# A change to a kernel

A Trainium2 kernel in raw Bass. Each change is traced through the code before it is run; then its result is given, and at the end why.

## The inputs

From the reference program:

~~~python
D_MODEL = 1024
BATCH = 1
SEQ = 256
DEPTH = 2
GRID_W = 64
CTX_LEN = 256
N_MIXERS = 4
HEAD_DIM = 64
ATTN_SCALE = HEAD_DIM ** -0.5
ROPE_THETA = 10000.0
NORM_EPS = 1e-6
Q_BLOCK = 128
N_MOD = 6
DA_HEADS = D_MODEL // (2 * HEAD_DIM)
NA_HEADS = D_MODEL // HEAD_DIM
NA_ROWS_MAX = 8
NA_COLS = 16
LRU_WIDTH = D_MODEL
LRU_BLOCK = 256
LRU_BLOCKS = LRU_WIDTH // LRU_BLOCK
LRU_CONV = 4
LRU_C = 8.0
GQA_Q_HEADS = D_MODEL // HEAD_DIM
GQA_KV_HEADS = GQA_Q_HEADS // 4
D_FF = 4 * D_MODEL
N_FOX = 6
N_DSA = 5
N_SB = 5
N_IDX_HEADS = 8
IDX_DIM = 64
TOPK_MAX = 256
N_MEM = 256
N_CA_HEADS = 4
CA_HEAD_DIM = 128
D_FF_2 = 2816
N_BRANCH = 3
HALF_STEP = 0.5
FGATE_BIAS_OFFSET = 3.0
FOX_W = N_FOX * HEAD_DIM
DSA_W = N_DSA * HEAD_DIM
SB_W = N_SB * HEAD_DIM
CA_W = N_CA_HEADS * CA_HEAD_DIM
IN_SPLITS = (3 * FOX_W, N_FOX, 3 * DSA_W, N_IDX_HEADS * IDX_DIM, IDX_DIM, N_IDX_HEADS, 3 * SB_W, N_BRANCH * D_MODEL)
_drawn_inputs = setup_inputs
def setup_inputs(seed=0):
    out = dict(first_inputs(seed))
    for name, value in second_inputs(seed + 1).items():
        if name != "x":
            out[name + "_2"] = value
    return out
def setup_inputs(seed=0):
    import zlib
    import numpy as np
    out = dict(_drawn_inputs(seed))
    spreads = {}
    factors = {'norm1_g': 6.374,
     'norm2_g': 3.005,
     'a_q_norm_g': 8.0,
     'a_k_norm_g': 8.0,
     'a_lambda_q1': 4.54,
     'a_lambda_k1': 5.833,
     'a_lambda_q2': 4.504,
     'a_lambda_k2': 5.464,
     'a_subln_g': 5.749,
     'b_q_norm_g': 8.0,
     'b_k_norm_g': 8.0,
     'b_rpb': 8.0,
     'ffn1_norm_2': 4.157,
     'mix_norm_2': 2.883,
     'b_fgate_2': 49.704,
     'ca_norm_2': 8.0,
     'mem_norm_2': 8.0,
     'ffn2_norm_2': 5.457,
     'final_norm_2': 7.895}
    for name, (base, spread) in spreads.items():
        noise = np.random.default_rng([zlib.crc32(name.encode()), seed]).standard_normal(out[name].shape)
        drawn = base * np.exp(spread * noise) if base else spread * noise
        out[name] = jnp.asarray(drawn.astype(out[name].dtype))
    for name, factor in factors.items():
        out[name] = (out[name] * factor).astype(out[name].dtype)
    return out
~~~

## The kernel

This version passes the check below. Parts that the changes do not touch are left out, as marked.

~~~python
import math
from contextlib import ExitStack
import numpy as np
import concourse.bass as bass
from concourse import mybir
F32 = mybir.dt.float32
F32R = mybir.dt.float32r
I32 = mybir.dt.int32
ALU = mybir.AluOpType
ACT = mybir.ActivationFunctionType
P = 128
D = 1024
KT = D // P
S = 256
CTX = slice(0, S)
LAT = slice(S, 2 * S)
ALL = slice(0, 2 * S)
DEPTH = 2
HEAD = 64
# ... lines 20 to 22 left out
N_MOD = 6
# ... lines 24 to 29 left out
NA_COLS, NA_ROWS_MAX = 16, 8
RPB_R, RPB_C = 2 * NA_ROWS_MAX - 1, 2 * NA_COLS - 1
N_FOX, N_DSA, N_SB, N_IDX = 6, 5, 5, 8
TOPK = min(256, S // 4)
FOX_W, DSA_W, SB_W = N_FOX * HEAD, N_DSA * HEAD, N_SB * HEAD
CA_HEADS, CA_W = 4, 512
# ... lines 36 to 39 left out
O_IK = O_IQ + N_IDX * HEAD
O_IW = O_IK + HEAD
# ... lines 42 to 48 left out
RING = 3
SPLIT = 2
# ... lines 51 to 96 left out
    tok = np.stack([p, p + P], 1)
# ... lines 98 to 108 left out
    half = HEAD // 2
# ... lines 110 to 117 left out
    def take(self, key):
        assert key not in self.where, key
        t = self.where[key] = self.n
        self.n += 1
        return self.banks[t % BANKS]
    def taken(self):
        return max(0, self.n - BANKS + 1)
    def nth(self, key):
        return self.where[key] + 1
# ... lines 127 to 137 left out
def units(kind):
    if kind == "diff":
        return [(h, t, 512 if t >= 2 else 256) for h in range(DA_HEADS) for t in (2, 3, 0, 1)]
    if kind == "near":
        return [(h, t, 512) for h in range(NA_HEADS) for t in range(2)]
    if kind == "mem":
        return [(h, t, 256) for h in range(CA_HEADS) for t in range(2)]
    return [(h, t, P * (t + 1)) for h in range(N_FOX if kind == "fox" else N_DSA) for t in range(2)]
# ... lines 146 to 151 stand in the diff
    return n if QK_MOD <= n <= MOD_BLOCKS else None
HEAD_NORM_STEPS = 4 * DA_HEADS + 9
def program(nc, I, out):
    ctx = ExitStack()
    with ctx:
# ... lines 157 to 159 left out
        def over(name, shape, at, dt=F32):
# ... lines 161 to 171 left out
        XT = place("XT", [P, KT, 2 * S])
        HTh = place("HTh", [P, KT, 2 * S], F32R)
        HTl = place("HTl", [P, KT, 2 * S], F32R)
        HTf = over("HTf", [P, KT, 2 * S], where["HTh"])
        Oa = over("Oa", [P, KT, 2 * S], where["HTl"])
        BIG = place("BIG", [P, 14336])
# ... lines 178 to 186 left out
        MOD = place("MOD", [P, DEPTH, N_MOD * KT, 2])
# ... lines 188 to 192 left out
        RS = place("RS", [P, 2 * S])
        RM = place("RM", [P, S])
        XQ = place("XQ", [P, 2, 2 * S])
# ... lines 196 to 198 left out
        Lb = place("Lb", [P, 4, 512])
        Pb = place("Pb", [P, 6, 512])
        PT = place("PT", [P, 2, 512])
        TMP = place("TMP", [P, 2, 512])
        SQ = place("SQ", [P, 2, 512])
        RQ = place("RQ", [P, 2, 512])
# ... lines 205 to 209 left out
        nkeep = RQ[:, 1, :].rearrange("p (t k) -> p t k", k=S)
# ... lines 211 to 217 left out
        def C(name):
            a, n = CONST[name]
            return con[:, a:a + n]
        def big(at, tiles, width):
            return BIG[:, at:at + tiles * width].rearrange("p (t n) -> p t n", n=width)
# ... lines 223 to 231 left out
        bias = [BIG[:, 2048:4096], BIG[:, 12288:14336], HTf[:, 4:8, :], Oa[:, 4:8, :]]
        bias = [(x if c < 2 else x.rearrange("p a b -> p (a b)")).rearrange("p (t h k) -> p t h k", t=2, h=4)
                for c, x in enumerate(bias)]
        FQ, FK, FV = big(0, 3, S), big(768, 3, S), big(1536, 2, FOX_W)
        DQ, DK, DV = big(2304, 3, S), big(3072, 3, S), big(3840, 2, DSA_W)
        IQ, IK = big(4480, 4, S), big(5504, 1, S)
# ... lines 238 to 252 stand in the diff
        v_full, v_free = sem("v_full"), sem("v_free")
        A, V = Pool(pa, a_full, a_free), Pool(pv, v_full, v_free)
        w_ready = [sem(f"w_ready{i}") for i in range(RING)]
# ... lines 256 to 258 left out
        t_ready = sem("t_ready")
# ... lines 260 to 289 left out
        z_log = sem("z_log")
        z_one = sem("z_one")
        z_exp = sem("z_exp")
        z_att = sem("z_att")
# ... lines 294 to 299 left out
        def columns(w, c0, n, split=True):
            tiles = w.shape[0] // P
            block_of(tiles, n, (0, tiles, 0, n, P, w[:, c0:c0 + n].rearrange("(t p) n -> p t n", p=P)), split=split)
        def by_columns(w, c0, c1, n=256, split=True):
            for c in range(c0, c1, n):
                columns(w, c, n, split)
# ... lines 306 to 338 left out
        def second_weights(l):
# ... lines 340 to 343 left out
            for o in (O_DSA, O_SB):
# ... lines 345 to 349 left out
                if o == O_DSA:
                    by_columns(w, O_IQ, O_IK)
                    ik = w[:, O_IK:O_IW + N_IDX].rearrange("(t p) n -> p t n", p=P)
                    block_of(KT, P + N_IDX, (0, KT, 0, HEAD, P, ik[:, :, 0:HEAD]),
                             (0, KT, HEAD, HEAD + N_IDX, P, ik))
            by_columns(w, O_GATE, O_GATE + 3 * D)
            head_out(I["w_fox_out_2"][l], N_FOX)
# ... lines 357 to 364 stand in the diff
            first_weights(i)
        for l in range(DEPTH):
            second_weights(l)
# ... lines 368 to 370 left out
        def halves_of(i):
            _, tiles, width, parts = blocks[i]
# ... lines 373 to 382 left out
        def col(name, k, n=1):
            return cols[:, ROWS[name] + k:ROWS[name] + k + n]
# ... lines 385 to 387 left out
            return ([((("dsa", l), "qk"), j, x[:, t, :]) for j, (x, t) in enumerate(pair_tiles(DQ, DK))]
                    + [((("iq", l), "qk"), j, IQ[:, j, :]) for j in range(4)] + [(("ik", l), 0, IK[:, 0, :])])
# ... lines 390 to 405 left out
        for name, key in (("norm1", "norm1_g"), ("norm2", "norm2_g"), ("bmod", "b_mod"), ("ffn1", "ffn1_norm_2"),
                          ("mix", "mix_norm_2"), ("ca", "ca_norm_2"), ("mem", "mem_norm_2"), ("ffn2", "ffn2_norm_2"),
                          ("c", "c"), ("subln", "a_subln_g")):
            put_rows(name, I[key].rearrange("l (k p) -> (l k) p", p=P))
        for name, key in (("cctx", "c_ctx"), ("final", "final_norm_2")):
            put_rows(name, I[key].rearrange("(k p) -> k p", p=P))
        for name, key in (("aq", "a_q_norm_g"), ("ak", "a_k_norm_g"), ("bq", "b_q_norm_g"), ("bk", "b_k_norm_g")):
# ... lines 413 to 421 left out
        def _(pe):
            seen = Seen()
            state = {"block": 0, "split": 0, "used": 0}
            def mm(o, lhsT, rhs, start, stop, full=None):
                m = nc.tensor.matmul(o, lhsT=lhsT, rhs=rhs, start=start, stop=stop)
                if full is not None:
                    m.then_inc(full, 1)
# ... lines 429 to 441 left out
            def split_slot():
                i, p = state["block"], state["split"]
                state["block"] += 1
                state["split"] += 1
                assert blocks[i][0]
                pe.wait_ge(w_split, 2 * (p + 1))
                return view(Wh[:, p % SPLIT, :], i), view(Wl[:, p % SPLIT, :], i)
# ... lines 449 to 454 left out
            def group3(pool, key, o, pairs, ready=False):
                if pool.taken():
                    pe.wait_ge(pool.free, pool.taken())
                bank = pool.take(key)
                for i, (a, b) in enumerate(pairs):
                    if ready:
                        pe.wait_ge(lo_ready, seen.more(lo_ready))
                    m = passes(o(bank), a, b, i == 0, i == len(pairs) - 1)
                m.then_inc(pool.full, 1)
            def group(pool, key, o, pairs):
                if pool.taken():
                    pe.wait_ge(pool.free, pool.taken())
                bank = pool.take(key)
                for i, (a, b, ready) in enumerate(pairs):
                    if ready is not None:
                        ready()
                    last = i == len(pairs) - 1
# ... lines 472 to 477 stand in the diff
                wh, wl = split_slot()
                tiles = wh.shape[1]
                def weight(k, c):
                    return wh[rows(k), k, c:c + P], wl[rows(k), k, c:c + P]
                if ready:
                    side_by_side([(pool, (key, n0 + j)) for j in range(len(offsets))], N, tiles,
                                 lambda k, j: weight(k, offsets[j]), x)
                else:
                    for j, c in enumerate(offsets):
                        group3(pool, (key, n0 + j), lambda b: b[:, 0:N], [(weight(k, c), x(k)) for k in range(tiles)])
                used(pool, (key, n0 + len(offsets) - 1))
            def side_by_side(keys, N, tiles, weight, x):
                banks = []
                for pool, key in keys:
                    if pool.taken():
                        pe.wait_ge(pool.free, pool.taken())
                    banks.append(pool.take(key))
                for k in range(tiles):
                    pe.wait_ge(lo_ready, seen.more(lo_ready))
                    for j, (pool, key) in enumerate(keys):
                        m = passes(banks[j][:, 0:N], weight(k, j), x(k), k == 0, k == tiles - 1)
                        if k == tiles - 1:
# ... lines 500 to 510 stand in the diff
                group(A, key, lambda b: b[:, 0:N],
                      [(C("ones")[:, 0:P], squares(k)[:, 0:N], lambda: pe.wait_ge(sq_ready, seen.more(sq_ready)))
                       for k in range(KT)])
            def turn_in(key, tok, tiles):
                for k in range(KT):
                    if V.taken():
                        pe.wait_ge(v_free, V.taken())
# ... lines 518 to 581 left out
            def sub(h):
                return slice(h % 2 * HEAD, h % 2 * HEAD + HEAD)
            def plain_scores(q, k):
                return lambda h, t, n, m: [(q[sub(h), h // 2, t * P:(t + 1) * P], k[sub(h), h // 2, 0:n])]
# ... lines 586 to 602 left out
                        def weight(k, f):
                            return wh[:, k, f * P:(f + 1) * P], wl[:, k, f * P:(f + 1) * P]
# ... lines 605 to 665 left out
            def ffn(l, which):
                tag = ("f", l, which)
                norm((tag, "n"), LAT)
                for j in range(FF2 // P):
                    wh, wl = split_slot()
                    keys = [(A, (tag, "g", j)), (V, (tag, "u", j))]
# ... lines 672 to 681 stand in the diff
                    if V.taken():
                        pe.wait_ge(v_free, V.taken())
                    b = V.take(((tag, "dn"), n))
                    for r in range(2):
                        wh, wl = split_slot()
# ... lines 687 to 696 left out
                        else:
                            m.then_inc(v_full, 1)
# ... lines 699 to 733 stand in the diff
                              [(IQ[sub(h), h // 2, t * P:(t + 1) * P], IK[sub(h), 0, 0:nk], None)])
                    if n == 6:
                        pe.wait_ge(f_ready, seen.more(f_ready))
                        if V.taken():
                            pe.wait_ge(v_free, V.taken())
# ... lines 739 to 743 left out
                def fox_scores(h, t, n, m):
                    q = slice(t * P, (t + 1) * P)
                    return [(FQ[sub(h), h // 2, q], FK[sub(h), h // 2, 0:n]),
                            (cumh[:, h, q], C("ones")[0:N_FOX, 0:n]),
# ... lines 748 to 797 stand in the diff
                          lambda h, t, n, m: [(CQ[:, h, t * P:(t + 1) * P], CK[:, h, 0:n])],
                          lambda h, t: CV[:, t, h * P:(h + 1) * P], P, lambda h: slice(0, P))
                pe.wait_ge(v_free, V.nth((("mem", l), "O", len(units("mem")) - 1)))
                for n in range(2):
# ... lines 802 to 804 left out
            for j in range(2):
                n = min(P, N_ROWS - j * P)
                if V.taken():
                    pe.wait_ge(v_free, V.taken())
# ... lines 809 to 832 left out
        def _(act):
            seen = Seen()
            steps = [0]
            def step(ins):
                steps[0] += 1
                ins.then_inc(act_step, 1)
                act.wait_ge(act_step, steps[0])
            qn_base = [0]
            prepared = [0]
            def prepare():
                p = prepared[0]
                if p == len(splits):
                    return
                prepared[0] += 1
                i = splits[p]
                act.wait_ge(w_ready[i % RING], loaded(i))
                if p >= SPLIT:
                    full, value = done[splits[p - SPLIT]]
                    act.wait_ge(full, value)
                for runs in halves_of(i):
                    for rows, a, b in runs:
                        ins = nc.scalar.activation(Wh[0:rows, p % SPLIT, a:b], ring[0:rows, i % RING, a:b], ACT.Copy)
                    ins.then_inc(w_hi, 1)
            def rounded(hi, t):
                act.wait_ge(t_ready, seen.more(t_ready))
                nc.scalar.activation(hi, t, ACT.Copy).then_inc(hi_ready, 1)
# ... lines 859 to 870 left out
            def log_exp_table():
                nc.scalar.preload_act_table_set("natural_log_exp_and_others")
            def inverse_root(root, mean, sums, count):
                nc.scalar.activation(root, sums, ACT.Ln, bias=C("eps"), scale=1.0 / count).then_inc(log_ready, 1)
# ... lines 875 to 881 stand in the diff
                inverse_root(root[:, 0:N], mean[:, 0:N], b[:, 0:N], D)
                if shift is not None:
                    for k in range(KT):
                        act.wait_ge(t_ready, seen.more(t_ready))
                        for half, w in halves(tcols):
# ... lines 887 to 895 stand in the diff
                act.wait_ge(a_full, A.nth(key))
                b = A.bank(key)
                nc.scalar.activation(dst, src(b), func, scale=scale).then_inc(a_free, 1)
            def next_modulation(n):
                if n < MOD_BLOCKS:
                    copy(("modr", 1, n), modtwo[:, n % 2, :], lambda b: b[0:2, 0:256])
                if n:
                    act.wait_ge(a_full, A.nth(("modt", 1, n - 1)))
                    b = A.bank(("modt", 1, n - 1))
                    for j in range(2):
                        t = 2 * (n - 1) + j
                        ins = nc.scalar.activation(MOD[:, 1, t, :], b[:, 2 * j:2 * j + 2], ACT.Identity,
                                                   bias=col("bmod", N_MOD * KT + t))
                    ins.then_inc(a_free, 1)
            def attention(tag, kind, todo, scale, also=lambda i: None):
# ... lines 911 to 924 left out
            def first_layer(i):
# ... lines 926 to 990 left out
                for c in range(FF1 // P // CHUNK + 1):
                    if c < FF1 // P // CHUNK:
                        if c >= 2:
                            act.wait_ge(v_full, V.nth((("dn", i, c - 2), KT - 1)))
# ... lines 995 to 999 left out
                    if c:
                        for half in range(2):
                            if c == FF1 // P // CHUNK and i == 0:
                                square_block(("dn", i, c - 1), half, 4, ALL)
                            else:
# ... lines 1005 to 1011 stand in the diff
                    if j >= 2:
                        act.wait_ge(v_free, V.nth((tag, "u", j - 2)))
                    nc.scalar.activation(XQ[:, j % 2, 0:S], b[:, 0:S], ACT.Silu).then_inc(a_free, 1)
                    prepare()
                    act.wait_ge(v_free, V.nth((tag, "u", j)))
                    nc.scalar.activation(HID2h[:, j, :], TMP[:, j % 2, 0:S], ACT.Copy).then_inc(hi_ready, 1)
# ... lines 1018 to 1020 left out
            def pairs_of(key, dst, scale=lambda j: 1.0, func=ACT.Copy):
                for j, x in enumerate(dst):
                    copy((key, j), x, lambda b: b[:, 0:S], scale(j), func)
                    if j % 2:
                        prepare()
            def section_values(key, dst, cut_):
# ... lines 1027 to 1030 left out
                for t in range(2):
# ... lines 1032 to 1035 left out
                        nc.scalar.activation(fga[:, t, :], b[:, cut_ + n:cut_ + n + N_FOX], ACT.Copy)
                    nc.scalar.activation(dst[:, t, 256:], b[:, cut_:cut_ + n], ACT.Copy).then_inc(a_free, 1)
                prepare()
# ... lines 1039 to 1045 stand in the diff
                    nc.scalar.activation(C("cos"), C("cos"), ACT.Sin).then_inc(rope_ok, 1)
                pairs_of(("fqk", l), [x[:, j, :] for x in (FQ, FK) for j in range(3)], lambda j: SCALE if j < 3 else 1.0)
                section_values(("fv", l), FV, 256 - N_FOX - 128)
# ... lines 1049 to 1062 left out
                for n in range(12):
# ... lines 1064 to 1066 left out
                    for t, h in index_steps(n):
# ... lines 1068 to 1070 left out
                        if i >= 2:
                            act.wait_ge(ix_used, seen_ix + i - 1)
                        nc.scalar.activation(TMP[:, i % 2, 0:nk], b[:, 0:nk], ACT.Relu).then_inc(a_free, 1)
# ... lines 1074 to 1108 stand in the diff
            nc.scalar.dma_start(con[:, P:], I["pack"][:, P:]).then_inc(const_in, 16)
            for at, name in ((0, "ctx"), (2, "x")):
                nc.scalar.dma_start(xtok[:, at:at + 2, :], I[name][0].rearrange("(t p) d -> p t d", p=P)).then_inc(tok_in, 16)
            act.wait_ge(const_in, 16)
            act.wait_ge(v_free, V.nth(("rows", 1)))
            nc.scalar.activation(cT[:, :, 0], col("c", 0, KT), ACT.Silu).then_inc(c_ready, 1)
            nc.scalar.activation(cT[:, :, 1], col("cctx", 0, KT), ACT.Silu).then_inc(c_ready, 1)
            act.wait_ge(lam_p, seen.more(lam_p))
            nc.scalar.activation(lamt[:, 2:4], lamt[:, 0:2], ACT.Exp).then_inc(lam_e, 1)
# ... lines 1118 to 1135 left out
        def _(dve):
# ... lines 1137 to 1139 left out
            def step(ins):
                steps[0] += 1
                ins.then_inc(dve_step, 1)
                dve.wait_ge(dve_step, steps[0])
            def halves(tcols):
                return [(LAT, 0)] if tcols == LAT else [(CTX, 1), (LAT, 0)]
            def copy_in(key, dst, src, lo=None):
                dve.wait_ge(v_full, V.nth(key))
                b = V.bank(key)
                ins = v.tensor_copy(dst, src(b))
                if lo is not None:
                    step(ins)
                    ins = v.tensor_tensor(lo, src(b), dst.bitcast(F32), ALU.subtract)
                ins.then_inc(v_free, 1)
            prepared = [0]
            def prepare():
                p = prepared[0]
                if p == len(splits):
                    return
                prepared[0] += 1
                i = splits[p]
                for half, runs in enumerate(halves_of(i)):
                    dve.wait_ge(w_hi, 2 * p + half + 1)
                    for rows, a, b in runs:
                        ins = v.tensor_tensor(Wl[0:rows, p % SPLIT, a:b], ring[0:rows, i % RING, a:b],
                                              Wh[0:rows, p % SPLIT, a:b].bitcast(F32), ALU.subtract)
                    ins.then_inc(w_split, 1)
            def rest(hi, lo, t):
                dve.wait_ge(hi_ready, seen.more(hi_ready))
                v.tensor_tensor(lo, t, hi.bitcast(F32), ALU.subtract).then_inc(lo_ready, 1)
                dve.wait_ge(lo_ready, seen.more(lo_ready))
# ... lines 1171 to 1173 left out
            def modulation():
# ... lines 1175 to 1184 left out
                v.tensor_tensor(MOD[:, 0, :, 1], b[:, 1:2 * n:2], col("bmod", 0, n), ALU.add).then_inc(v_free, 1)
# ... lines 1186 to 1191 left out
            def newton(r, x, t):
                step(v.scalar_tensor_tensor(t, r, -0.5, r, ALU.mult, ALU.mult))
                step(v.tensor_tensor(t, t, x, ALU.mult))
                step(v.scalar_tensor_tensor(r, t, 1.5, r, ALU.add, ALU.mult))
# ... lines 1196 to 1202 stand in the diff
                            ins = v.scalar_tensor_tensor(TMP[:, k % 2, half], XT[:, k, half], gain(k), r, ALU.mult, ALU.mult)
                        ins.then_inc(t_ready, 1)
                    if k:
                        j = k - 1
# ... lines 1207 to 1216 stand in the diff
                root(key, RS, tcols.stop - tcols.start)
# ... lines 1218 to 1226 stand in the diff
                    b = V.bank(keys(k))
                    for half, w in halves(tcols):
                        at = half.start - tcols.start
# ... lines 1230 to 1234 left out
            def residual(keys, factor, tiles=range(KT), per_block=0):
                for k in tiles:
                    dve.wait_ge(v_full, V.nth(keys(k)))
# ... lines 1238 to 1283 left out
            def sub(h):
                return slice(h % 2 * HEAD, h % 2 * HEAD + HEAD)
            def two_heads(at):
                def place_of(h, t):
                    r, q = sub(h), slice(t * P, (t + 1) * P)
                    return r, quarter(HTh, at + h // 2)[r, q], quarter(HTl, at + h // 2)[r, q]
                return place_of
# ... lines 1291 to 1376 left out
            def search(t, part, parts):
# ... lines 1378 to 1382 left out
                for _ in range(TOPK // 8 // parts):
                    step(v.max(top8[:, :], w))
                    step(v.match_replace(w, top8[:, :], w, TAKEN))
# ... lines 1386 to 1393 stand in the diff
                    dst = M[:, n, :] if br == 0 else T1
                    v.tensor_tensor(dst, b[:, 0:S], G[:, br * KT + n, :], ALU.mult).then_inc(v_free, 1)
# ... lines 1396 to 1398 left out
                    if br == 2:
                        dve.wait_ge(v_free, V.nth(key))
# ... lines 1401 to 1407 stand in the diff
                if l == 0:
                    angles()
# ... lines 1410 to 1412 left out
                for t in range(2):
                    dve.wait_ge(a_free, A.nth((("fv", l, 1), t)))
                    ins = v.tensor_tensor(fga[:, t, :], fga[:, t, :], bfg[:, l, :], ALU.add)
                ins.then_inc(fb_ready, 1)
# ... lines 1417 to 1440 left out
                for n in range(12):
                    prepare()
                    for t, h in index_steps(n):
# ... lines 1444 to 1446 left out
                        if h == 0:
                            ins = v.tensor_scalar(s, x, wix[:, t, h:h + 1], None, ALU.mult)
                        else:
                            ins = v.scalar_tensor_tensor(s, x, wix[:, t, h:h + 1], s, ALU.mult, ALU.add)
# ... lines 1451 to 1453 left out
                    if n == 6:
                        copy_in(("cum", l), cum, lambda b: b[0:N_FOX, 0:S])
                        dve.wait_ge(v_free, V.nth(("cum", l)))
                        for h in range(N_FOX):
                            ins = v.tensor_scalar(cumh[:, h, :], cum, C("ident")[0:N_FOX, h:h + 1], None, ALU.mult)
                        ins.then_inc(ch_ready, 1)
                    if 2 <= n < 6:
                        search(0, n - 2, 4)
                    if 6 <= n < 10:
# ... lines 1463 to 1501 stand in the diff
                                                              for x in (HTh, HTl)))
                residual(lambda k: (("co", l), k), 1.0, range(KT), 4)
# ... lines 1504 to 1616 left out
~~~

## The check

Each version is built for the chip and then run in the instruction-level simulator with its race detector on. The run must end, and the outputs must be finite and agree with the reference within bounds. A version can fail by a data race, a semaphore race, a deadlock, NaN or inf, wrong values, a read of memory that it has not written, or a refusal by the build. The simulator fills memory that was never written with NaN and refuses most reads of bytes that still belong to an earlier tile.

## Change 1, to the kernel above

~~~diff
--- before.py
+++ after.py
@@ -146,6 +146,11 @@
 def head_norm(i, lag):
     h, rest = divmod(i - lag, 4)
     return h if rest == 0 and 0 <= h < DA_HEADS else None
+def stick_step(i, lag):
+    h, rest = divmod(i - lag, 2)
+    return h if rest == 0 and 0 <= h < N_SB else None
+STICK_STEPS = 2 * (N_SB - 1) + 7
+BRANCH_STEPS = (1, 11)
 def modulation_step(i):
     places = (0, 1, 3, 5, 6)
     n = QK_MOD + i // 8 * 5 + (places.index(i % 8) if i % 8 in places else -99)
@@ -238,15 +243,16 @@
         cumh, cum = big(4480, 6, S)[0:N_FOX], T1[0:N_FOX, :]
         SQb, SK, SV = big(6016, 3, S), big(6784, 3, S), big(7552, 2, SB_W)
         G = big(8192, 24, S)
-        Z, ZL = big(0, N_SB, 512), big(N_SB * 512, N_SB, 512)
+        Z, ZL = big(4480, 3, 512), big(0, 4, 512)
         M = G[:, 0:KT, :]
         CQ, CK, CV = big(2304, 4, S), big(3328, 4, S), big(4352, 2, CA_W)
         memtok = big(12288, 2, D)
         otok = big(0, 2, D)
         def quarter(t, j):
             return t[:, j // 2, j % 2 * S:(j % 2 + 1) * S]
+        X_AT, MEM_AT = 8, 0
         O_AT = {"fox": 0, "dsa": 3, "sb": 6, "near": 0, "mem": 0}
-        M_AT = (9, 10, 11, 12, 13, 14, 15, 0)
+        M_AT = (9, 10, 11, 12, 13, 14, 15, 8)
         pa = [ctx.enter_context(nc.psum_tensor(f"pa{i}", [P, 512], F32)) for i in range(BANKS)]
         pv = [ctx.enter_context(nc.psum_tensor(f"pv{i}", [P, 512], F32)) for i in range(BANKS)]
         a_full, a_free = sem("a_full"), sem("a_free")
@@ -357,8 +363,8 @@
             head_out(I["w_dsa_out_2"][l], N_DSA)
             head_out(I["w_sb_out_2"][l], N_SB)
             by_columns(I["w_out_2"][l], 0, D)
+            by_columns(I["ca_w_kv_2"][l], 0, 2 * CA_W)
             by_columns(I["ca_w_q_2"][l], 0, CA_W)
-            by_columns(I["ca_w_kv_2"][l], 0, 2 * CA_W)
             by_columns(I["ca_w_o_2"][l], 0, D, 512)
             ffn_weights(I["ffn2_w_gu_2"][l], I["ffn2_w_down_2"][l])
         for i in range(DEPTH):
@@ -472,6 +478,8 @@
                     mm(o(bank), a, b, i == 0, last, pool.full if last else None)
             def ht(cols_):
                 return lambda k: (HTh[:, k, cols_], HTl[:, k, cols_])
+            def hx(k):
+                return quarter(HTh, X_AT + k), quarter(HTl, X_AT + k)
             def quarters(at, rows=lambda k: slice(0, P)):
                 return lambda k: (quarter(HTh, at(k))[rows(k), :], quarter(HTl, at(k))[rows(k), :])
             def linear(pool, key, n0, offsets, x, N, ready=False, rows=lambda k: slice(0, P)):
@@ -500,11 +508,15 @@
                             m.then_inc(pool.full, 1)
             def tokens_major(pool, key, w, toks, n=256, c=0):
                 for t, tok in enumerate(toks):
+                    if isinstance(tok, tuple):
+                        x = [[quarter(y, tok[0] + k)[:, tok[1] * P:(tok[1] + 1) * P] for y in (HTh, HTl)] for k in range(KT)]
+                    else:
+                        x = [(HTh[:, k, tok], HTl[:, k, tok]) for k in range(KT)]
                     group3(pool, (key, t), lambda b: b[:, 0:n],
-                           [((HTh[:, k, tok], HTl[:, k, tok]), (w[0][:, k, c:c + n], w[1][:, k, c:c + n]))
-                            for k in range(KT)])
+                           [(x[k], (w[0][:, k, c:c + n], w[1][:, k, c:c + n])) for k in range(KT)])
                 used(pool, (key, len(toks) - 1))
             LAT_TOKS = [slice(S + t * P, S + (t + 1) * P) for t in range(2)]
+            X_TOKS = [(X_AT, t) for t in range(2)]
             CTX_TOKS = [slice(t * P, (t + 1) * P) for t in range(2)]
             def norm(key, tcols):
                 N = tcols.stop - tcols.start
@@ -672,10 +684,10 @@
                     def weight(k, s):
                         return wh[:, k, s * P:(s + 1) * P], wl[:, k, s * P:(s + 1) * P]
                     if j == 0:
-                        side_by_side(keys, S, KT, weight, ht(LAT))
+                        side_by_side(keys, S, KT, weight, hx)
                     else:
                         for s, (pool, key) in enumerate(keys):
-                            group3(pool, key, lambda b: b[:, 0:S], [(weight(k, s), ht(LAT)(k)) for k in range(KT)])
+                            group3(pool, key, lambda b: b[:, 0:S], [(weight(k, s), hx(k)) for k in range(KT)])
                     used(V, (tag, "u", j))
                 half = FF2 // P // 2
                 for n in range(KT):
@@ -699,35 +711,35 @@
                             used(V, ((tag, "dn"), n))
             def section_pairs(tag):
                 for j, offsets in enumerate(((0, P), (0, HEAD), (0, P))):
-                    linear(A, (tag, "qk"), 2 * j, offsets, ht(LAT), S)
+                    linear(A, (tag, "qk"), 2 * j, offsets, hx, S)
             def section_values(key):
                 for n in range(2):
-                    tokens_major(A, key + (n,), split_slot(), LAT_TOKS)
+                    tokens_major(A, key + (n,), split_slot(), X_TOKS)
             def rotate(tag, j, x):
                 pe.wait_ge(a_free, A.nth((tag, j)))
                 group(V, (tag, j, "r"), lambda b: b[:, 0:S], [(C("halves"), x, None)])
             def mixer(l):
                 norm(("mix", l), LAT)
                 for n in range(3):
-                    linear(A, ("fqk", l), 2 * n, (0, P), ht(LAT), S, n == 0)
+                    linear(A, ("fqk", l), 2 * n, (0, P), hx, S, n == 0)
                 section_values(("fv", l))
                 tag = ("dsa", l)
                 section_pairs(tag)
                 section_values(("dv", l))
                 for n in range(2):
-                    linear(A, (("iq", l), "qk"), 2 * n, (0, P), ht(LAT), S)
+                    linear(A, (("iq", l), "qk"), 2 * n, (0, P), hx, S)
                 wh, wl = split_slot()
-                group3(A, (("ik", l), 0), lambda b: b[:, 0:S], [((wh[:, k, 0:P], wl[:, k, 0:P]), ht(LAT)(k)) for k in range(KT)])
-                tokens_major(V, ("iw", l), (wh, wl), LAT_TOKS, N_IDX, P)
+                group3(A, (("ik", l), 0), lambda b: b[:, 0:S], [((wh[:, k, 0:P], wl[:, k, 0:P]), hx(k)) for k in range(KT)])
+                tokens_major(V, ("iw", l), (wh, wl), X_TOKS, N_IDX, P)
                 turns = rotations(l)
                 for j, offsets in enumerate(((0, P), (0, HEAD), (0, P))):
-                    linear(A, (("sb", l), "qk"), 2 * j, offsets, ht(LAT), S)
+                    linear(A, (("sb", l), "qk"), 2 * j, offsets, hx, S)
                     for key, n, x in turns[4 * j:4 * j + 4]:
                         rotate(key, n, x)
                 section_values(("sv", l))
                 pe.wait_ge(q_ready, seen.more(q_ready, len(turns)))
                 for n in range(12):
-                    linear(A, ("g", l), 2 * n, (0, P), ht(LAT), S)
+                    linear(A, ("g", l), 2 * n, (0, P), hx, S)
                     for t, h in index_steps(n):
                         nk = P * (t + 1)
                         group(A, ("ix", l, t, h), lambda b: b[:, 0:nk],
@@ -748,50 +760,56 @@
                             (C("minus")[0:N_FOX, :], cumh[:, h, 0:n])]
                 attention(("fox", l), "fox", units("fox"), fox_scores,
                           lambda h, t: FV[:, t, h * HEAD:(h + 1) * HEAD], HEAD, sub)
-                attention(("dsa", l, "att"), "dsa", units("dsa"), plain_scores(DQ, DK),
-                          lambda h, t: DV[:, t, h * HEAD:(h + 1) * HEAD], HEAD, sub)
-                def branch(br):
+                def branch(br, columns_):
                     at, heads = ((O_AT["fox"], N_FOX), (O_AT["dsa"], N_DSA), (O_AT["sb"], N_SB))[br]
                     rows = lambda k: slice(0, P if 2 * k + 2 <= heads else HEAD)
-                    for c in range(2):
+                    for c in columns_:
                         linear(V, ("br", l, br), 4 * c, (0, P, 2 * P, 3 * P), quarters(lambda k: at + k, rows), S, False, rows)
-                for h in range(N_SB):
-                    if V.taken():
-                        pe.wait_ge(v_free, V.taken())
-                    b = V.take(("z", l, h))
-                    for t in range(2):
-                        mm(b[:, t * S:(t + 1) * S], SK[sub(h), h // 2, t * P:(t + 1) * P], SQb[sub(h), h // 2, :],
-                           True, True, v_full if t else None)
-                branch(0)
-                for i in range(N_SB + 2):
-                    if i < N_SB:
-                        h = i
+                def stick(step_):
+                    h = stick_step(step_, 0)
+                    if h is not None:
+                        if V.taken():
+                            pe.wait_ge(v_free, V.taken())
+                        b = V.take(("z", l, h))
+                        for t in range(2):
+                            mm(b[:, t * S:(t + 1) * S], SK[sub(h), h // 2, t * P:(t + 1) * P], SQb[sub(h), h // 2, :],
+                               True, True, v_full if t else None)
+                    h = stick_step(step_, 3)
+                    if h is not None:
                         pe.wait_ge(z_one, seen.more(z_one))
-                        l1 = SQ[:, h % 2, :]
+                        l1 = Z[:, h % 3, :]
                         if V.taken():
                             pe.wait_ge(v_free, V.taken())
                         b = V.take(("za", l, h))
                         mm(b[:, 0:S], C("later"), l1[:, 0:S], True, False)
                         mm(b[:, 0:S], C("ones")[:, 0:P], l1[:, S:2 * S], False, True)
                         mm(b[:, S:2 * S], C("later"), l1[:, S:2 * S], True, True, v_full)
-                    if i >= 2:
-                        h = i - 2
+                    h = stick_step(step_, 6)
+                    if h is not None:
                         pe.wait_ge(z_att, seen.more(z_att))
                         group(V, ("zo", l, h), lambda b: b[sub(h), 0:S],
-                              [(SV[:, t, h * HEAD:(h + 1) * HEAD], PT[:, h % 2, t * S:(t + 1) * S], None) for t in range(2)])
+                              [(SV[:, t, h * HEAD:(h + 1) * HEAD], TMP[:, h % 2, t * S:(t + 1) * S], None) for t in range(2)])
+                    if step_ in BRANCH_STEPS:
+                        branch(0, [BRANCH_STEPS.index(step_)])
+                pe.wait_ge(v_free, V.nth((("fox", l), "O", 2 * N_FOX - 1)))
+                attention(("dsa", l, "att"), "dsa", units("dsa"), plain_scores(DQ, DK),
+                          lambda h, t: DV[:, t, h * HEAD:(h + 1) * HEAD], HEAD, sub, stick)
+                for step_ in range(2 * N_DSA + 3, STICK_STEPS):
+                    stick(step_)
+                branch(1, range(2))
                 pe.wait_ge(v_free, V.nth(("zo", l, N_SB - 1)))
-                branch(1)
-                branch(2)
+                branch(2, range(2))
                 for n in range(4):
                     linear(V, ("mo", l), 2 * n, (0, P), quarters(lambda k: M_AT[k]), S, n == 0)
             def cross(l):
+                mem = quarters(lambda k: MEM_AT + k)
+                linear(A, ("ck", l), 0, (0, P), mem, S, True)
                 norm(("ca", l), LAT)
+                linear(A, ("ck", l), 2, (0, P), mem, S)
                 for n in range(2):
-                    linear(A, ("cq", l), 2 * n, (0, P), ht(LAT), S, n == 0)
+                    tokens_major(A, ("cv", l, n), split_slot(), [(MEM_AT, t) for t in range(2)])
                 for n in range(2):
-                    linear(A, ("ck", l), 2 * n, (0, P), ht(CTX), S)
-                for n in range(2):
-                    tokens_major(A, ("cv", l, n), split_slot(), CTX_TOKS)
+                    linear(A, ("cq", l), 2 * n, (0, P), hx, S, n == 0)
                 for t in range(2):
                     pe.wait_ge(a_free, A.nth((("cv", l, 1), t)))
                 attention(("mem", l), "mem", units("mem"),
@@ -875,7 +893,7 @@
                 nc.scalar.activation(mean, sums, ACT.Identity, bias=C("eps"), scale=1.0 / count)
                 act.wait_ge(log_ready, seen.more(log_ready))
                 nc.scalar.activation(root, root, ACT.Exp, scale=-0.5).then_inc(a_free, 1)
-            def norm(key, tcols, root, shift=None, mean=XQ[:, 0, :], out_cols=None, layer=0):
+            def norm(key, tcols, root, shift=None, mean=XQ[:, 0, :], split=False, layer=0):
                 N = tcols.stop - tcols.start
                 act.wait_ge(a_full, A.nth(key))
                 b = A.bank(key)
@@ -887,9 +905,9 @@
                             ins = nc.scalar.activation(HTh[:, k, half], TMP[:, k % 2, half], ACT.Identity,
                                                        bias=MOD[:, layer, shift * KT + k, w:w + 1])
                         ins.then_inc(hi_ready, 1)
-                elif out_cols is not None:
+                elif split:
                     for k in range(KT):
-                        rounded(HTh[:, k, out_cols], TMP[:, k % 2, out_cols])
+                        rounded(quarter(HTh, X_AT + k), TMP[:, k % 2, 0:S])
             def halves(tcols):
                 return [(LAT, 0)] if tcols == LAT else [(CTX, 1), (LAT, 0)]
             def copy(key, dst, src, scale=1.0, func=ACT.Copy):
@@ -1005,7 +1023,7 @@
                                 prepare()
             def ffn(l, which):
                 tag = ("f", l, which)
-                norm((tag, "n"), LAT, RS, None, XQ[:, 0, :], LAT)
+                norm((tag, "n"), LAT, RS, split=True)
                 for j in range(FF2 // P):
                     act.wait_ge(a_full, A.nth((tag, "g", j)))
                     b = A.bank((tag, "g", j))
@@ -1039,7 +1057,7 @@
             def section(tag, q, k):
                 pairs_of((tag, "qk"), [x[:, t, :] for x, t in pair_tiles(q, k)], lambda j: SCALE if j < 3 else 1.0)
             def mixer(l):
-                norm(("mix", l), LAT, RS, None, XQ[:, 0, :], LAT)
+                norm(("mix", l), LAT, RS, split=True)
                 if l == 0:
                     act.wait_ge(ang_ok, seen.more(ang_ok))
                     nc.scalar.activation(C("sin"), C("sin"), ACT.Sin).then_inc(rope_ok, 1)
@@ -1074,35 +1092,45 @@
                         i += 1
                 log_exp_table()
                 attention(("fox", l), "fox", units("fox"), 1.0)
-                attention(("dsa", l, "att"), "dsa", units("dsa"), 1.0)
-                log_exp_table()
-                for h in range(N_SB):
-                    act.wait_ge(v_free, V.nth(("z", l, h)))
-                    step(nc.scalar.activation(ZL[:, h, :], Z[:, h, :], ACT.Abs))
-                    step(nc.scalar.activation(ZL[:, h, :], ZL[:, h, :], ACT.Exp, scale=-1.0))
-                for h in range(N_SB):
-                    nc.scalar.activation(ZL[:, h, :], ZL[:, h, :], ACT.Ln, bias=C("ones")[:, 0:1]).then_inc(z_log, 1)
-                for c in range(2):
-                    prepare()
-                for h in range(N_SB):
-                    act.wait_ge(v_free, V.nth(("za", l, h)))
-                    nc.scalar.activation(TMP[:, h % 2, :], ZL[:, h, :], ACT.Exp).then_inc(z_exp, 1)
+                def stick(step_):
+                    h = stick_step(step_, 1)
+                    if h is not None:
+                        act.wait_ge(v_free, V.nth(("z", l, h)))
+                        e = ZL[:, h % 4, :]
+                        step(nc.scalar.activation(e, Z[:, h % 3, :], ACT.Abs))
+                        step(nc.scalar.activation(e, e, ACT.Exp, scale=-1.0))
+                        nc.scalar.activation(e, e, ACT.Ln, bias=C("ones")[:, 0:1]).then_inc(z_log, 1)
+                    h = stick_step(step_, 4)
+                    if h is not None:
+                        act.wait_ge(v_free, V.nth(("za", l, h)))
+                        nc.scalar.activation(TMP[:, h % 2, :], ZL[:, h % 4, :], ACT.Exp).then_inc(z_exp, 1)
+                    if step_ - 1 in BRANCH_STEPS:
+                        prepare()
+                attention(("dsa", l, "att"), "dsa", units("dsa"), 1.0, stick)
+                for step_ in range(2 * N_DSA + 2, STICK_STEPS):
+                    stick(step_)
                 for c in range(2):
                     prepare()
                 for n in range(KT):
                     rounded(quarter(HTh, M_AT[n]), TMP[:, n % 2, 0:S])
                     if n % 4 == 3:
                         prepare()
+                for k in range(KT):
+                    rounded(quarter(HTh, MEM_AT + k), TMP[:, k % 2, 0:S])
                 for n in range(4):
                     square_block(("mo", l), n, 2, LAT)
             def cross(l):
-                norm(("ca", l), LAT, RS, None, XQ[:, 0, :], ALL)
-                pairs_of(("cq", l), [CQ[:, j, :] for j in range(4)])
-                pairs_of(("ck", l), [CK[:, j, :] for j in range(4)])
+                for j in range(4):
+                    copy((("ck", l), j), CK[:, j, :], lambda b: b[:, 0:S])
+                    if j % 2:
+                        prepare()
+                    if j == 1:
+                        norm(("ca", l), LAT, RS, split=True)
                 for n in range(2):
                     for t in range(2):
                         copy((("cv", l, n), t), CV[:, t, n * 256:(n + 1) * 256], lambda b: b[:, 0:256])
                     prepare()
+                pairs_of(("cq", l), [CQ[:, j, :] for j in range(4)])
                 attention(("mem", l), "mem", units("mem"), CA_SCALE)
                 for n in range(2):
                     square_block(("co", l), n, 4, LAT)
@@ -1196,7 +1224,7 @@
             def root(key, r, N, mean=XQ[:, 0, :]):
                 dve.wait_ge(a_free, A.nth(key))
                 newton(r[:, 0:N], mean[:, 0:N], NT[:, 0:N])
-            def normed(terms, shift=None):
+            def normed(terms, shift):
                 for k in range(KT + 1):
                     if k < KT:
                         for half, gain, r in terms:
@@ -1207,10 +1235,7 @@
                         dve.wait_ge(hi_ready, seen.more(hi_ready))
                         for half, _, _ in terms:
                             t, hi = TMP[:, j % 2, half], HTh[:, j, half].bitcast(F32)
-                            if shift is None:
-                                ins = v.tensor_tensor(HTl[:, j, half], t, hi, ALU.subtract)
-                            else:
-                                ins = v.scalar_tensor_tensor(HTl[:, j, half], t, shift(j, half), hi, ALU.add, ALU.subtract)
+                            ins = v.scalar_tensor_tensor(HTl[:, j, half], t, shift(j, half), hi, ALU.add, ALU.subtract)
                         ins.then_inc(lo_ready, 1)
                         dve.wait_ge(lo_ready, seen.more(lo_ready))
             def norm_mod(key, tcols, which, i):
@@ -1218,9 +1243,15 @@
                 normed([(half, lambda k, w=w: AM[:, which, k, w:w + 1],
                          RS[:, half.start - tcols.start:half.start - tcols.start + S]) for half, w in halves(tcols)],
                        lambda k, half: MOD[:, i, 3 * which * KT + k, (half != LAT):(half != LAT) + 1])
+            def normed_quarters(tcols, gain, r, at):
+                for k in range(KT + 1):
+                    if k < KT:
+                        v.scalar_tensor_tensor(TMP[:, k % 2, 0:S], XT[:, k, tcols], gain(k), r, ALU.mult, ALU.mult).then_inc(t_ready, 1)
+                    if k:
+                        rest(quarter(HTh, at + k - 1), quarter(HTl, at + k - 1), TMP[:, (k - 1) % 2, 0:S])
             def norm(key, name, k0):
                 root(key, RS, S)
-                normed([(LAT, lambda k: col(name, k0 + k), RS[:, 0:S])])
+                normed_quarters(LAT, lambda k: col(name, k0 + k), RS[:, 0:S], X_AT)
             def residual_gated(keys, i, gate, tcols, per_block):
                 for k in range(KT):
                     dve.wait_ge(v_full, V.nth(keys(k)))
@@ -1386,8 +1417,8 @@
                 if part == parts - 1:
                     step(v.tensor_scalar(w, w, 0.5 * (NEG + TAKEN), NEG, ALU.is_gt, ALU.mult))
                     step(v.tensor_tensor(nkeep[:, t, 0:n], w, causal, ALU.min))
-            def merge(l, br):
-                for n in range(KT):
+            def merge(l, br, blocks_=range(2)):
+                for n in [4 * c + j for c in blocks_ for j in range(4)]:
                     key = (("br", l, br), n)
                     dve.wait_ge(v_full, V.nth(key))
                     b = V.bank(key)
@@ -1401,7 +1432,7 @@
                         t = TMP[:, n % 2, 0:S]
                         v.tensor_tensor(t, M[:, n, :], T1, ALU.add).then_inc(t_ready, 1)
                         rest(quarter(HTh, M_AT[n]), quarter(HTl, M_AT[n]), t)
-                    if n % 4 == 3:
+                    if br and n % 4 == 3:
                         prepare()
             def mixer(l):
                 norm(("mix", l), "mix", l * KT)
@@ -1463,39 +1494,48 @@
                         search(1, n - 6, 4)
                 attention(("fox", l), "fox", units("fox"),
                           lambda h, t, n: [(0, n, C("ncausal")[:, t * S:t * S + n])], 1.0, two_heads(O_AT["fox"]))
-                attention(("dsa", l, "att"), "dsa", units("dsa"),
-                          lambda h, t, n: [(0, n, nkeep[:, t, 0:n])], 1.0, two_heads(O_AT["dsa"]))
-                for h in range(N_SB):
-                    copy_in(("z", l, h), Z[:, h, :], lambda b: b[:, 0:512])
                 dve.wait_ge(a_free, A.nth((("g", l), 23)))
-                merge(l, 0)
-                for i in range(N_SB + 3):
-                    if i < N_SB:
-                        z, lb, l1 = Z[:, i, :], ZL[:, i, :], Lb[:, i % 2, :]
+                def stick(step_):
+                    h = stick_step(step_, 0)
+                    if h is not None:
+                        copy_in(("z", l, h), Z[:, h % 3, :], lambda b: b[:, 0:512])
+                    h = stick_step(step_, 2)
+                    if h is not None:
+                        z, lb = Z[:, h % 3, :], ZL[:, h % 4, :]
                         dve.wait_ge(z_log, seen.more(z_log))
                         step(v.scalar_tensor_tensor(lb, z, 0.0, lb, ALU.min, ALU.subtract))
-                        step(v.tensor_tensor(l1, lb, z, ALU.subtract))
-                        v.tensor_tensor(SQ[:, i % 2, :], l1, C("before"), ALU.mult).then_inc(z_one, 1)
-                    if 0 <= i - 1 < N_SB:
-                        h = i - 1
+                        step(v.tensor_tensor(z, lb, z, ALU.subtract))
+                        v.tensor_tensor(z, z, C("before"), ALU.mult).then_inc(z_one, 1)
+                    h = stick_step(step_, 3)
+                    if h is not None:
                         dve.wait_ge(v_full, V.nth(("za", l, h)))
                         b = V.bank(("za", l, h))
-                        v.tensor_tensor(ZL[:, h, :], b[:, 0:512], ZL[:, h, :], ALU.add).then_inc(v_free, 1)
-                    if 0 <= i - 2 < N_SB:
-                        h = i - 2
+                        v.tensor_tensor(ZL[:, h % 4, :], b[:, 0:512], ZL[:, h % 4, :], ALU.add).then_inc(v_free, 1)
+                    h = stick_step(step_, 5)
+                    if h is not None:
                         dve.wait_ge(z_exp, seen.more(z_exp))
-                        v.tensor_tensor(PT[:, h % 2, :], TMP[:, h % 2, :], C("before"), ALU.mult).then_inc(z_att, 1)
-                    if i >= 3:
-                        h = i - 3
+                        w = TMP[:, h % 2, :]
+                        v.tensor_tensor(w, w, C("before"), ALU.mult).then_inc(z_att, 1)
+                    h = stick_step(step_, 6)
+                    if h is not None:
                         hi, lo = [quarter(x, O_AT["sb"] + h // 2)[sub(h), :] for x in (HTh, HTl)]
                         copy_in(("zo", l, h), hi, lambda b: b[sub(h), 0:S], lo)
+                    if step_ in BRANCH_STEPS:
+                        merge(l, 0, [BRANCH_STEPS.index(step_)])
+                    if step_ - 1 in BRANCH_STEPS:
+                        prepare()
+                attention(("dsa", l, "att"), "dsa", units("dsa"),
+                          lambda h, t, n: [(0, n, nkeep[:, t, 0:n])], 1.0, two_heads(O_AT["dsa"]), stick)
+                for step_ in range(2 * N_DSA + 3, STICK_STEPS):
+                    stick(step_)
                 merge(l, 1)
                 merge(l, 2)
+                normed_quarters(CTX, lambda k: col("mem", l * KT + k), RM[:, :], MEM_AT)
                 residual(lambda k: (("mo", l), k), 1.0, range(KT), 2)
             def cross(l):
-                root(("ca", l), RS, S)
-                normed([(CTX, lambda k: col("mem", l * KT + k), RM[:, :]), (LAT, lambda k: col("ca", l * KT + k), RS[:, 0:S])])
-                for _ in range(6):
+                prepare()
+                norm(("ca", l), "ca", l * KT)
+                for _ in range(5):
                     prepare()
                 attention(("mem", l), "mem", units("mem"), lambda h, t, n: [(0, n, zeros(n))], CA_SCALE,
                           lambda h, t: (slice(0, P),) + tuple(quarter(x, O_AT["mem"] + h)[:, t * P:(t + 1) * P]
~~~

### Trace

1. Hunks in order.
 - `stick_step`, `STICK_STEPS = 15`, `BRANCH_STEPS = (1, 11)` are added.
 - `Z` moves to BIG 4480..6016 (3 slots) and `ZL` to BIG 0..2048 (4 slots). `X_AT = 8`, `MEM_AT = 0`, and the last `M_AT` goes from 0 to 8.
 - The ca kv weights come before the q weights.
 - PE: `hx`, tuple tokens in `tokens_major`, ffn and mixer reads through `hx`. `stick` runs inside the dsa attention, `branch` takes column lists, and cross is reordered.
 - ACT: `norm(split=True)`, `stick`, MEM rounding after M, and cross reordered.
 - DVE: `normed` needs a shift, `normed_quarters` is new, `merge` takes blocks, `stick` is new, and cross is changed.

2. Names and shapes. `quarter(t, j)` for j = 8..15 is tiles 4..7, two 256-column halves each. For 0..7 it is tiles 0..3. X and MEM are therefore disjoint. `hx(k)` is [128, 256] in both HTh and HTl. A tuple token cuts 128 of those columns, the same shapes as `HTh[:, k, tok]`. Writers: ACT `rounded(quarter(HTh, X_AT + k), ...)`, and DVE `rest(..., quarter(HTl, at + k - 1), ...)` with `at = X_AT`. Both sides and the PE name the same bytes.

3. `normed_quarters`, trips. k=0 writes TMP[0] and increments t_ready. k=1 writes TMP[1], then `rest` for 0 waits hi_ready and afterwards lo_ready. k=2 rewrites TMP[0] after both of its readers are done. k=8 does only rest(7). That gives eight t_ready, eight hi_ready and eight lo_ready, matching eight `rounded` calls and eight PE waits with `ready`.

4. Do the new overlays kill live data? ZL 0..2048 lies over FQ, FK and part of FV. Z lies exactly over cumh (4480 + 6*256 = 6016) and ends where SQb begins. DQ at 2304, DK and DV up to 4480 stay clear. The PE issues z0 after the whole fox attention, behind `pe.wait_ge(v_free, V.nth((("fox", l), "O", 2 * N_FOX - 1)))`. DVE writes Z[0] only after v_full of z0. The tensor engine page states that matmuls complete in program order, so the cumh reads are over. ACT writes ZL[0] after v_free of z0.

5. Stick pipeline, h=0: z at step 0; ACT Abs/Exp/Ln at 1; DVE z_one at 2; PE za and the DVE add at 3; ACT Exp at 4; DVE z_att at 5; PE zo and its copy at 6. Last, h=4: 8, 9, 10, 11, 12, 13, 14. Each wait looks at the same or an earlier step. The trailing loops run PE and DVE 13..14 and ACT 12..14. They fit attention loops of 13, 13 and 12 trips; those loops are left out.

6. Slot reuse. Z[0] is rewritten by z3 at step 6. PE read it in za0, whose v_full DVE waited for at step 3; ACT read it before z_log. ZL[0] is rewritten for h=4 at step 9 after ACT's own Exp at 4, and DVE's add was awaited there. TMP[0] is rewritten for h=2 at step 8 behind v_free of za2 (DVE step 7). DVE had waited v_full of zo0 at step 6, so the PE read is past. In-place `z` has `step` between its dependent operations; in-place `w` is a single instruction.

7. V pool order must equal free order. Even steps: PE takes z, then zo; DVE frees z, then zo. Odd steps: za, then the branch; DVE adds za, then merges. At step 11 both sides go za4, br 4..7. The position of `also` beside the attention's own V entries is in left-out lines.

8. Bank pressure at step 1: four branch takes follow z0. If BANKS is 4, the fourth needs the entry before the first branch bank freed, which lies at or before this step on DVE. z1 at step 2 needs br0 freed, and DVE merges at step 1. No cycle shows.

9. Weight preparation. After twelve gate blocks, fox-out 0 and 1 would be split. ACT and DVE `stick` prepare at steps 2 and 12 gives dsa-out 0 and 1, whose predecessors are the branch blocks of steps 1 and 11. `merge(l, 0)` lost its prepare through `if br and`, so DVE has 2 + 2 + 2; ACT has 2 + 2 + 2. DVE's step-12 prepare waits on ACT `stick(12)`, which needs za4, br 7 and the loaded weight block. Balanced.

10. `branch(1)` now precedes the wait on zo4. What covers the last dsa output, quarter 5? With BANKS 4 the first take only guarantees frees up to four entries back, which may stop short of unit 9's O. But PE's step 14 waited on `z_att` for h=4, an increment DVE makes in `stick(13)`, after its attention loop and thus after that copy. The PSUM page calls the VectorE queue strict FIFO, yet the Trainium skill does not state completion order for two Vector writes outright. The intervening DVE work (zo3's copy with its `step`, the wait on z_exp) stands between them, and an instruction that increments later on this pipe follows the earlier write. This is the thinnest cover in the change.

11. Branch 0 reads quarters 0..2 behind the explicit fox wait. Branch 2 has the zo4 wait. sb occupies quarters 6, 7 and 8, and `M_AT[7]` is 8. Is quarter 8 overwritten while branch 2 reads it? Merge 2 with n=7 first waits v_full of (br, 2, 7), the last group of that branch, so every read is complete. n=0..6 write 9..15, which no branch reads; the gates that read X there are long complete.

12. MEM quarters 0..7 are written after merge 2 ends, hence after all branches. M stays in 8..15 for `mo`. The ca norm rewrites 8..15 after its root, whose PE sum follows `mo` in order. Mem attention's O goes to quarters 0..3 after ck and cv, which PE issued before. RM was read by cross before, now after the merges; its writer is in left-out lines. BIG 12288 for memtok lies under G, which suggests the memory rows are handled before the gates.

13. Cross order. PE A takes: ck0, ck1, ca norm, ck2, ck3, cv, cq. ACT: copy 0, copy 1, prepare, norm, copy 2, copy 3, prepare, cv with two prepares, cq with two. Same order. Weights: kv0..3 then q0..1, the PE order. Prepares: ACT 6, DVE 1 + 5. The first waits on kv0 in use by ck0..1, issued before the norm on PE, so no circle forms. CK and CV overwrite DK, DV and part of Z, all finished by then.

14. Squares for `mo` are written while MEM is live; `squares` is left out, so its place cannot be checked. The same holds for whether attention uses TMP. Activation tables: Abs, Exp and Ln run under the set loaded before fox, which holds exp and ln, with abs as filler. The new matmul operands Z and TMP are fp32 SBUF, as SQ and PT were.

15. Weighing: no printed line breaks. The riskiest access is the `branch(1)` read of quarter 5, closed by `pe.wait_ge(z_att, ...)` at step 14. What remains is a possible data race through the left-out squares or attention scratch. The forecast is a pass.

Verdict before the run: it passes the check (chance of passing: 77 in 100).

### Result

The version failed with a data race.

~~~text
RaceCondition: Single-core race (core 0)
READ(BIG_54) without proper synchronization with prior op WRITE(BIG_54) which is Activation instruction #1341, but this READ is only synchronized with Activation instructions through #1340.
Prior Instruction I-22786 : ACT Activation wait:S[a_full]>=416 out=[dt.float32@BIG_54_set+2304:[[14336, 128], [1, 256]]] in=[dt.float32@pa3_set:[[512, 128], [1, 256]], 0, 1, 0] func=ActivationFunctionType.Copy  update:S[a_free]++1
Current Instruction I-11847 :  PE Matmult wait:S[v_free]>=495 out=[dt.float32@pv2_set:[[512, 128], [1, 256]]] in=[dt.float32@BIG_54_set+3328:[[14336, 128], [1, 256]], dt.float32@BIG_54_set+2304:[[14336, 128], [1, 128]]] start_tensor_calc=True stop_tensor_calc=True tile_size=(128, 128) tile_position=(0, 0)  update:S[v_full]++1
~~~

## Trying a fix

The PE matmul into pv2 reads BIG at 3328 (CK[:, 0]) and 2304 (CQ[:, 0]): the first mem score. The ACT Copy from pa3 writes CQ[:, 0], waiting a_full>=416. The matmul's own wait, v_free>=495, is for its V bank and orders no such copy. PE `cross` guards the attention only by waiting on a_free for ("cv", l, 1), tokens 0 and 1. Formerly cv was the last A group, so that count covered cq and ck. The change moved cq behind cv on PE and ACT without moving the wait; all four CQ copies now lie beyond it. A guard that reaches the last cq copy, (("cq", l), 3), closes this gap. a_free is counted in ACT order, so one wait there also covers ck and cv, for every head. Trace step 13 checked only the order of groups. No other printed wait shows the slip.

~~~diff
--- before.py
+++ after.py
@@ -811,6 +811,5 @@
                 for n in range(2):
                     linear(A, ("cq", l), 2 * n, (0, P), hx, S, n == 0)
-                for t in range(2):
-                    pe.wait_ge(a_free, A.nth((("cv", l, 1), t)))
+                pe.wait_ge(a_free, A.nth((("cq", l), 3)))
                 attention(("mem", l), "mem", units("mem"),
                           lambda h, t, n, m: [(CQ[:, h, t * P:(t + 1) * P], CK[:, h, 0:n])],
~~~

The new wait follows all four CQ copies, and with them the CK and CV copies, before any mem score is issued. It should not deadlock: PE has already issued every cq group, and the ACT prepare between the copies likely needs only the first q block used. Counts and space stay as they were. What remains is a later fault in cross, ffn or the second layer that this race hid, likely small. Chance of passing: 83 in 100.

The patched version passed the check.

The run confirms that a wait for the fourth cq copy closes the reported race and that nothing else fails; it was not run on a chip. The patch cures the fault and keeps the new order of cross. Scores of head 0 still wait for all four copies, as before the change. "Trace step 13 checked only the order of groups" is false: that step also counted prepares and looked at the bytes that CK and CV overwrite.

## Why change 1 failed

The rule is in the code, with the architecture page of the Trainium skill: engines run in parallel, and only a semaphore orders them. A count on `a_free` covers ACT's copies up to the named one and nothing behind it. Before the change that name came after every `CQ` copy. A chip has the same gap: PE could read old bytes whenever ACT lags; how often was not measured.

The trace in hindsight. Step 13 went wrong. It listed PE's takes and ACT's copies, found "Same order", counted prepares, and turned to bytes overwritten in BIG. It never asked which wait lets the attention read `CQ`. Equal order on two engines keeps the counts matched to their entries, but it does not make a reader wait for a writer.

The deciding lines stand as context in the cross hunk, directly below the moved `linear(A, ("cq", l), 2 * n, ...)`. Numbering cross's A entries shows it: ck0, ck1, norm, ck2, ck3, four cv, then cq0 to cq3. The wait stops at the ninth entry, while `CQ` is written after the tenth to thirteenth.

Step 15 therefore named the wrong riskiest access: it chose quarter 5 and `z_att`, where no fault was reported, and the patched version keeps that code. Its "no printed line breaks" is false. It looked for a race in left-out scratch, although this one is printed.

To carry over. When producers on one in-order engine are reordered and the consumer waits on a count keyed to the formerly last one, check that the key still names the last producer of every operand read, or an entry behind it.
